# A change to a kernel

A Trainium2 kernel in raw Bass. Each change is traced through the code before it is run; then its result is given, and at the end why.

## The inputs

From the reference program:

~~~python
D_MODEL = 1024
BATCH = 1
SEQ = 128
DEPTH = 1
DEC_BATCH = 1
DEC_SEQ = 1024
PAST_LEN = 128
GRID_W = 64
N_HEADS = 16
HEAD_DIM = 64
D_RWKV = N_HEADS * HEAD_DIM
D_CONV = D_MODEL
CONV_W = 3
D_DECAY_LORA = 64
D_AAA_LORA = 64
D_GATE_LORA = 128
D_FF = 4 * D_MODEL
N_BRANCH = 2
D_IN_PROJ = 3 * D_RWKV + 2 * D_DECAY_LORA + 2 * D_AAA_LORA + D_GATE_LORA + 3 * D_CONV + N_BRANCH * D_MODEL
EPS = 1e-6
LNX_EPS = 64e-5
kernel_name = 'bidir_rwkv7_shortconv_flow_step'
_drawn_inputs = setup_inputs
def setup_inputs(seed: int = 0) -> dict:
    key = jax.random.key(seed)
    ks = jax.random.split(key, 32)
    def nrm(i, shape, scale):
        return scale * jax.random.normal(ks[i], shape, dtype=jnp.float32)
    st_shape = (DEC_BATCH, DEPTH, N_HEADS, HEAD_DIM, HEAD_DIM)
    return {
        'x_prompt': nrm(0, (BATCH, SEQ, D_MODEL), 1.0),
        'x_sample': nrm(1, (DEC_BATCH, DEC_SEQ, D_MODEL), 1.0),
        'state_rwkv_fwd': nrm(2, st_shape, 0.5),
        'state_rwkv_bwd': nrm(3, st_shape, 0.5),
        'c': nrm(4, (DEC_BATCH, D_MODEL), 1.0),
        'c_ctx': nrm(5, (D_MODEL,), 1.0),
        'norm1_g': 1.0 + nrm(6, (DEPTH, D_MODEL), 0.05),
        'norm2_g': 1.0 + nrm(7, (DEPTH, D_MODEL), 0.05),
        'w_ada': nrm(8, (DEPTH, D_MODEL, 6 * D_MODEL), 0.5 * D_MODEL ** -0.5),
        'b_ada': nrm(9, (DEPTH, 6 * D_MODEL), 0.02),
        'w_in': nrm(10, (DEPTH, D_MODEL, D_IN_PROJ), D_MODEL ** -0.5),
        'w0': -1.0 + nrm(11, (DEPTH, 2, D_RWKV), 0.3),
        'w2': nrm(12, (DEPTH, 2, D_DECAY_LORA, D_RWKV), 0.1),
        'a0': nrm(13, (DEPTH, 2, D_RWKV), 0.1),
        'a2': nrm(14, (DEPTH, 2, D_AAA_LORA, D_RWKV), 0.5 * D_AAA_LORA ** -0.5),
        'g2': nrm(15, (DEPTH, D_GATE_LORA, D_RWKV), D_GATE_LORA ** -0.5),
        'k_k': 0.85 + nrm(16, (DEPTH, D_RWKV), 0.05),
        'k_a': 1.0 + nrm(17, (DEPTH, D_RWKV), 0.05),
        'r_k': nrm(18, (DEPTH, N_HEADS, HEAD_DIM), 0.1),
        'lnx_w': 1.0 + nrm(19, (DEPTH, D_RWKV), 0.05),
        'lnx_b': nrm(20, (DEPTH, D_RWKV), 0.02),
        'conv_w': nrm(21, (DEPTH, CONV_W, D_CONV), CONV_W ** -0.5),
        'w_pa': nrm(22, (DEPTH, D_RWKV, D_MODEL), D_RWKV ** -0.5),
        'w_pb': nrm(23, (DEPTH, D_CONV, D_MODEL), D_CONV ** -0.5),
        'w_o': nrm(24, (DEPTH, D_MODEL, D_MODEL), D_MODEL ** -0.5),
        'w_ff1': nrm(25, (DEPTH, D_MODEL, D_FF), D_MODEL ** -0.5),
        'w_ff2': nrm(26, (DEPTH, D_FF, D_MODEL), D_FF ** -0.5),
        'final_norm_g': 1.0 + nrm(27, (D_MODEL,), 0.05),
    }
def setup_inputs(seed=0):
    import zlib
    import numpy as np
    out = dict(_drawn_inputs(seed))
    spreads = {}
    factors = {'state_rwkv_fwd': 8.0,
     'state_rwkv_bwd': 8.0,
     'k_k': 22.925,
     'lnx_w': 8.0,
     'lnx_b': 42.744,
     'norm2_g': 3.048}
    for name, (base, spread) in spreads.items():
        noise = np.random.default_rng([zlib.crc32(name.encode()), seed]).standard_normal(out[name].shape)
        drawn = base * np.exp(spread * noise) if base else spread * noise
        out[name] = __import__('jax').numpy.asarray(drawn.astype(out[name].dtype))
    for name, factor in factors.items():
        out[name] = (out[name] * factor).astype(out[name].dtype)
    return out
~~~

## The kernel

This version passes the check below. Parts that the changes do not touch are left out, as marked.

~~~python
from contextlib import ExitStack
import concourse.bass as bass
from concourse import mybir
F32 = mybir.dt.float32
BF16 = mybir.dt.bfloat16
F32R = mybir.dt.float32r
ALU = mybir.AluOpType
ACT = mybir.ActivationFunctionType
P = 128
D = 1024
KT = D // P
LAT, CTX = 1024, 128
T = LAT + CTX
G = 3
GN = T // G
C = 128
NC_LAT = LAT // C
NC = T // C
PAIRS = 8
HD = 64
ROW = 64
FFE = 8
HB = 4
WAVE = 6
RING = 4
LEVELS = 6
# ... lines 27 to 45 left out
N_BRANCH = KT
# ... lines 47 to 49 left out
PL_G2, PL_W, PL_B, PL_ST = 0, 128, 129, 130
PL = PL_ST + 2 * HD
# ... lines 52 to 63 left out
class Fills:
# ... lines 65 to 69 left out
        self.at = {x: n for n, x in enumerate(order)}
# ... lines 71 to 75 left out
    def bank(self, p, name, cg):
# ... lines 77 to 89 left out
UNITS = PAIRS * NC
SETS = 5
LOADS = 5
TOKS = 4
# ... lines 94 to 103 stand in the diff
        return []
    if j > 4:
        return [(p, FIN_ORDER[j - 5], NC * p + j - 5)]
    return [(p - 1, FIN_ORDER[4 + j], NC * (p - 1) + 4 + j)] if p else []
TAIL = [(PAIRS - 1, FIN_ORDER[i], NC * (PAIRS - 1) + i) for i in range(4, NC)]
class Chain:
    def __init__(self, eng, sem):
        self.eng, self.sem, self.n = eng, sem, 0
    def step(self, ins):
        ins.then_inc(self.sem, 1)
        self.n += 1
    def settle(self):
        self.eng.wait_ge(self.sem, self.n)
def flow_step(nc, xs, xp, wblocks, pack, packl, vecs, csil_in, consts, gfin, y_out, yp_out, st_out):
    ctx = ExitStack()
    with ctx:
        def sem(name):
            return ctx.enter_context(nc.semaphore(name))
        def scratch(name, shape):
            return nc.dram_tensor(name, shape, F32, kind="Internal").ap()
# ... lines 124 to 133 stand in the diff
        wsp = [[sb(ctx, f"wsp{x}{q}", [P, KT, P], F32R) for x in range(2)] for q in range(2)]
        ident = sb(ctx, "ident", [P, P])
        bones = sb(ctx, "bones", [P, P])
        ones = sb(ctx, "ones", [P, P])
        sel = sb(ctx, "sel", [P, 2])
# ... lines 139 to 153 left out
        gmask = sb(pair_st, "gmask", [P, 2, 4 * P], BF16)
        trimc = sb(pair_st, "trimc", [P, 9, 2, HD], BF16)
        gl = sb(pair_st, "gl", [P, T])
        emid = sb(pair_st, "emid", [P, PAIRS, 2, NC])
        gstep = sb(pair_st, "gstep", [P, PAIRS, 2, NC])
# ... lines 159 to 179 left out
        sc = ExitStack()
        gmat = [sb(sc, f"gmat{q}", [P, 2, 2, 4, P]) for q in range(SETS)]
        xt = sb(sc, "xt", [P, 4, 2, HD])
        ltc = [sb(sc, f"ltc{q}", [P, 2, HD]) for q in range(3)]
# ... lines 184 to 197 stand in the diff
        pl = [sb(sc, f"pl{q}", [P, PL]) for q in range(2)]
        sc.close()
# ... lines 200 to 239 left out
        names = """mul1_ok x_in held_in cst_in mask_in pro_full pro_act pro_dve xt_out0 xt_out1 cst_ok ss_ok rs_a1 xnrm_ok csil_a csil_ok ada1_full
            mrow1_ok mt1_full xlo_dve xlo_pool wsplit_hi wsplit_lo gl_ok pk_in half_ok fill_full kksq_ok logw_ok lw_ok kf_ok exp_ok op_ok kd_ok prod_ok conv_ok bon_ok
# ... lines 242 to 248 stand in the diff
        S = {n: ctx.enter_context(nc.semaphore(n)) for n in names}
        w_full = [ctx.enter_context(nc.semaphore(f"w_full{s}")) for s in range(RING)]
        bon_in = [ctx.enter_context(nc.semaphore(f"bon_in{s}")) for s in range(5)]
        u_in = [ctx.enter_context(nc.semaphore(f"u_in{s}")) for s in range(LOADS)]
        ev = {e: ctx.enter_context(nc.semaphore(f"emptied_by_{e}")) for e in "AD"}
# ... lines 254 to 263 left out
        halves_of = [slice(0, HD), slice(HD, P)]
        def at_level(s, i):
            both = [(v, lev) for v, lev in ((s + 2, i), (s + 1, 3 + i)) if 0 <= v < UNITS]
            return sorted(both, key=lambda x: x[0] % 2)
        def round_of(s, i):
            return 3 * (s + 2) + i
        def sums(n):
            return min(n, 3 * UNITS + 2)
        def place_of(v):
            return 2 * (v % 2) + v // 2 % 2
# ... lines 274 to 279 left out
        def levels_of(both):
            at = [lev for v, lev in both]
            if len(at) == 2 and at[1] < at[0]:
                at[1] += LEVELS
            return pick(at)
        def a3(x):
            return x.rearrange("p (c t) -> p c t", t=C)
        block = ctx.enter_context(nc.Block())
        @block.sync
        def _(sp):
# ... lines 290 to 346 left out
            def unit_in(v):
                p, j = divmod(v, NC)
                q = v % LOADS
                if j == 0:
# ... lines 351 to 357 stand in the diff
            def pl_load(p):
                if p >= 2:
                    sp.wait_ge(S["xa_ok"], NC * (p - 1))
                sp.dma_start(pl[p % 2][:], packl[p]).then_inc(S[f"pl_in{p % 2}"], 16)
            def bonus_in(p, c, n):
                if n >= 5:
                    sp.wait_ge(S["xa_ok"], n - 4)
                sp.dma_start(fbon[:, n % 5, :], bon_d[p, :, c * C:(c + 1) * C]).then_inc(bon_in[n % 5], 16)
            for n in ("ar00", "ar01", "ar10", "ar11", "bk00", "bk01", "bk10", "bk11", "v"):
                sp.wait_ge(S["so_" + n], 16 * PAIRS)
# ... lines 368 to 375 left out
            for s in range(UNITS):
# ... lines 377 to 386 left out
                for q, c, n in finals(s - 1):
                    sp.wait_ge(S["xa_ok"], n + 1)
                    sp.dma_start(xa_d[q, :, c * C:(c + 1) * C], yf[q % 2][:, c * C:(c + 1) * C]).then_inc(S[f"xa_out{q % 2}"], 16)
                if j == 5 and 1 <= p < PAIRS - 1:
                    pl_load(p + 1)
                if (p, j) == (PAIRS - 1, 2):
# ... lines 393 to 399 stand in the diff
                bonus_in(q, c, n)
            for q, c, n in finals(UNITS - 1) + TAIL:
                sp.wait_ge(S["xa_ok"], n + 1)
                sp.dma_start(xa_d[q, :, c * C:(c + 1) * C], yf[q % 2][:, c * C:(c + 1) * C]).then_inc(S[f"xa_out{q % 2}"], 16)
# ... lines 404 to 408 left out
        def _(pool):
# ... lines 410 to 423 left out
            for s in range(2, N_DENSE):
                split_low(s)
# ... lines 426 to 432 stand in the diff
                    GT(m1t[v % 2][:], ltc[q][:], two(m1c[:]), ALU.mult).then_inc(S["m1_ok"], 1)
                else:
                    GT(lm[v % 2][part - 1][:], ltc[q][:], two(offm[:, part - 1, :]), ALU.mult).then_inc(S[f"lm{part - 1}_ok"], 1)
            def trimmed(s, i):
                both, n = at_level(s, i), round_of(s, i)
                if n:
                    pool.wait_ge(S["xt_ok"], sums(n))
                    pool.wait_ge(S["p1_full"], n)
                if i == 0 and there(s + 2):
                    pool.wait_ge(S["xt0_ok"], s + 3)
# ... lines 443 to 449 left out
            def there(v):
                return 0 <= v < UNITS
# ... lines 452 to 472 left out
            def gate_load(w):
                src = gb_d[w] if w < N_BRANCH else ga_d[w - N_BRANCH]
# ... lines 475 to 509 left out
        def _(pe):
            def mm(out, lhsT, rhs, start, stop):
                return nc.tensor.matmul(out, lhsT, rhs, start=start, stop=stop)
# ... lines 513 to 590 left out
            for p in range(PAIRS):
                pe.wait_ge(S["pk_in"], 16 * p + 16)
                for name, cg in LOW_RANK:
                    d = int(name[1])
                    ds = slice(d * HD, (d + 1) * HD)
                    at, src = (PK_W2, wl) if name[0] == "w" else (PK_A2, al)
                    o = free_bank(p, name, cg)
                    mm(o[:, :GN], pk[ds, at + d * P:at + (d + 1) * P], src[ds, cols(cg)], True, True).then_inc(S["fill_full"], 1)
                for name in AFTER:
# ... lines 600 to 607 left out
                    else:
                        pe.wait_ge(ev["A"], FL.emptied(p, "v")[1])
                        for cg in range(G):
                            o = free_bank(p, name, cg)
                            for i in range(G):
                                t = G * cg + i
                                ins = nc.tensor.transpose(o[:, i * P:(i + 1) * P], vf[:, t * C:(t + 1) * C], ident[:])
                            ins.then_inc(S["fill_full"], 1)
            for e in "AD":
                pe.wait_ge(ev[e], max(n for x, n in FL.count if x == e))
            def gram(v, d):
# ... lines 619 to 644 stand in the diff
                ins.then_inc(S["x0_full"], 1)
            def turn(s, i):
                both, n = at_level(s, i), round_of(s, i)
                if n:
                    pe.wait_ge(S["xt_ok"], sums(n))
                if i == 0 and there(s):
                    pe.wait_ge(S["tt_ok"], s + 1)
                if i == 0 and there(s + 2):
# ... lines 653 to 659 stand in the diff
                for v, lev in both:
                    if lev < LEVELS - 1:
                        pe.wait_ge(S[f"lm{lev}_ok"], v + 1)
                pe.wait_ge(S["xtb_ok"], n + 1)
# ... lines 664 to 670 stand in the diff
                            if lev < LEVELS - 1:
                                ins = mm(inv[halves_of[h], i, to], lm[v % 2][lev][b, h, :], xtb[b, x, h, :], True, True)
                            else:
                                ins = mm(inv[halves_of[h], i, to], gmat[v % SETS][b, 1 - i, h, 0, other], xtb[b, x, h, :], True, True)
                ins.then_inc(S["p1_full"], 1)
            def right(s, i):
                both, n = at_level(s, i), round_of(s, i)
# ... lines 678 to 748 stand in the diff
                modulation_tiles(banks[3], w, S["ada_full"])
            def modulation_turned(g):
# ... lines 751 to 756 left out
            def there(v):
                return 0 <= v < UNITS
            for s in range(-4, UNITS):
                p, j = divmod(s, NC)
                for i in range(3):
# ... lines 762 to 764 left out
                    if i == 0 and there(s + 3):
                        gram(s + 3, 1)
                    if i == 1 and there(s + 3):
                        token_major(s + 3)
                    if i == 2 and there(s + 4):
# ... lines 770 to 783 stand in the diff
                    if i == 0 and there(s) and j == 4:
                        pe.wait_ge(S["ada_ok"], p + 1)
# ... lines 786 to 789 left out
                    if there(s) and j == 2 and i == 2:
# ... lines 791 to 797 stand in the diff
            for x in finals(UNITS - 1):
# ... lines 799 to 805 stand in the diff
                variance(*x)
            pe.wait_ge(S["xa_ok"], UNITS)
# ... lines 808 to 880 left out
        def _(act):
# ... lines 882 to 947 left out
            for p in range(PAIRS):
# ... lines 949 to 994 left out
                empty(p, "zb", lambda cg: cv[:, cols(cg)], ACT.Tanh, scale=0.5)
# ... lines 996 to 1024 stand in the diff
            def squares_of(p, c, n):
                act.wait_ge(S["yc_ok"], n + 1)
                A(fsq[:, n % 5, :], yf[p % 2][:, c * C:(c + 1) * C], ACT.Square).then_inc(S["ysq_ok"], 1)
            def deviation(p, c, n):
                act.wait_ge(S["var_full"], n + 1)
                if n >= 5:
                    act.wait_ge(S["xa_ok"], n - 4)
                A(fstd[:, n % 5, :], place(n), ACT.Sqrt, scale=1.0 / HD, bias=eps_t[:, 1:2]).then_inc(S["std_ok"], 1)
            def there(v):
                return 0 <= v < UNITS
            act.wait_ge(S["zero_ok"], 1)
# ... lines 1036 to 1056 stand in the diff
                    if there(s) and j == 3 and i == 0:
                        act.wait_ge(S["ada_full"], 4 * p + 4)
# ... lines 1059 to 1065 stand in the diff
            for x in TAIL:
                deviation(*x)
            def high(b, it=0, per=0, before=0):
# ... lines 1069 to 1072 left out
                A(wsp[b % 2][0][:], ring[slot][:], ACT.Copy).then_inc(S["wh_ok"], 1)
            act.wait_ge(S["xa_ok"], UNITS)
# ... lines 1075 to 1131 left out
        def _(dve):
            V = nc.vector
            ch = Chain(dve, S["dve_chain"])
            mul, add, sub = ALU.mult, ALU.add, ALU.subtract
            stt = V.scalar_tensor_tensor
# ... lines 1137 to 1282 left out
            for n in ("ar00", "ar01", "ar10", "ar11", "bk00", "bk01", "bk10", "bk11", "v"):
                dve.wait_ge(S["so_" + n], 16 * PAIRS)
            dve.wait_ge(S["fill_full"], FL.full(PAIRS - 1, "zb"))
            for e in "AD":
# ... lines 1287 to 1300 stand in the diff
            def turned(s, i):
# ... lines 1302 to 1351 stand in the diff
                    return banks[2][:, k * P:(k + 1) * P]
                return banks[(0, 4, 2)[k] + i // 4][:, (i % 4) * P:(i % 4 + 1) * P]
            def centred(p, c, n):
                dve.wait_ge(S["mu_full"], n + 1)
                y = yf[p % 2][:, c * C:(c + 1) * C]
                stt(y, place(n, 0), -1.0 / HD, y, mul, add).then_inc(S["yc_ok"], 1)
            def scaled(p, c, n):
# ... lines 1359 to 1368 left out
                dve.wait_ge(S["gate_full"], n + 1)
                stt(y, y, pl[p % 2][:, PL_B:PL_B + 1], place(n, 2), add, mul).then_inc(S["xa_ok"], 1)
            def there(v):
                return 0 <= v < UNITS
            first_state(0)
            for s in range(-4, UNITS):
                p, j = divmod(s, NC)
                for i in range(3):
# ... lines 1377 to 1411 stand in the diff
            for x in TAIL:
                centred(*x)
            dve.wait_ge(S["gate_full"], UNITS)
# ... lines 1415 to 1427 left out
            for x, (raw, hi, lo) in enumerate(((xb, xb_hi, xb_lo), (xa, xa_hi, xa_lo))):
# ... lines 1429 to 1431 left out
                for m in range(KT):
                    w = N_BRANCH * x + m
                    dve.wait_ge(S[f"gt_in{w % 4}"], 16 * (w // 4 + 1))
                    for cg in range(G):
                        n = G * w + cg
                        dve.wait_ge(S["o_full"], n + 1)
                        part = mix_raw[:, m, cols(cg)]
# ... lines 1439 to 1481 left out
            with dve.Fori(0, FFE) as i:
                for n in range(G * HB):
                    bank = banks[(n_ff + n) % WAVE][:, :GN]
# ... lines 1485 to 1520 left out
    for lev in range(LEVELS):
# ... lines 1522 to 1558 left out
        first = {"r": 0, "k": 8, "v": 16, "cb": 27, "cc": 35, "ch": 43, "za": 51, "zb": 59}
# ... lines 1560 to 1593 left out
    ins = [nc.dram_tensor(n, a.shape, mybir.dt.from_np(a.dtype), kind="ExternalInput").ap() for n, a in arrays.items()]
# ... lines 1595 to 1600 left out
~~~

## The check

Each version is built for the chip and then run in the instruction-level simulator with its race detector on. The run must end, and the outputs must be finite and agree with the reference within bounds. A version can fail by a data race, a semaphore race, a deadlock, NaN or inf, wrong values, a read of memory that it has not written, or a refusal by the build. The simulator fills memory that was never written with NaN and refuses most reads of bytes that still belong to an earlier tile.

## Change 1, to the kernel above

~~~diff
--- before.py
+++ after.py
@@ -94,10 +94,15 @@
 FIN_ORDER = [3, 4, 2, 5, 1, 6, 0, 7, 8]
 def chunk(d, j):
     return j if d == 0 or j == NC_LAT else NC_LAT - 1 - j
-def first_there(d, j):
-    return j < NC_LAT // 2 or (j == NC_LAT and d == 0)
-def arrivals(u, d, first):
-    return sum(1 for v in range(u + 1) for e in range(2) if first_there(e, v % NC) == first and (v < u or e <= d))
+def y_by_act(j):
+    return j < NC_LAT // 2 or j == NC_LAT
+def y_seen(u):
+    p, j = divmod(u, NC)
+    if y_by_act(j):
+        return "ya_ok", 5 * p + (j + 1 if j < NC_LAT else 5)
+    return "yd_ok", 4 * p + j - 3
+def y_place(d, j):
+    return 0 if j == NC_LAT else d if j < NC_LAT // 2 else 1 - d
 def finals(s):
     p, j = divmod(s, NC)
     if s < 0 or s >= UNITS:
@@ -124,10 +129,12 @@
         xt_d, xa_d, xb_d, ga_d, gb_d, bon_d = (scratch(n, [KT, P, T]) for n in ("xt_d", "xa_d", "xb_d", "ga_d", "gb_d", "bon_d"))
         op_d = scratch("op_d", [PAIRS, 2, NC, P, 4, C])
         v_d = scratch("v_d", [PAIRS, NC, P, P])
-        banks = [ctx.enter_context(nc.psum_tensor(f"bank{i}", [P, 512], F32)) for i in range(4)]
+        gbank = ctx.enter_context(nc.psum_tensor("gbank", [P, 2, 512], F32))
+        banks = [gbank[:, 0, :], gbank[:, 1, :]]
+        banks += [ctx.enter_context(nc.psum_tensor(f"bank{i}", [P, 512], F32)) for i in range(2, 4)]
         inv = ctx.enter_context(nc.psum_tensor("inv", [P, 2, 512], F32))
-        banks += [inv[:, 0, :], inv[:, 1, :]]
-        banks += [ctx.enter_context(nc.psum_tensor(f"bank{i}", [P, 512], F32)) for i in range(6, 8)]
+        ser = ctx.enter_context(nc.psum_tensor("ser", [P, 2, 512], F32))
+        banks += [inv[:, 0, :], inv[:, 1, :], ser[:, 0, :], ser[:, 1, :]]
         def sb(st, name, shape, dt=F32):
             return st.enter_context(nc.sbuf_tensor(name, shape, dt))
         ring = [sb(ctx, f"ring{s}", [P, KT, P]) for s in range(RING)]
@@ -184,14 +191,15 @@
         lm = [[sb(sc, f"lm{q}{lev}", [P, 2, HD]) for lev in range(LEVELS - 1)] for q in range(2)]
         m1t = [sb(sc, f"m1t{q}", [P, 2, HD]) for q in range(2)]
         tc, xtb, p1 = (sb(sc, n, [P, 2, 2, HD]) for n in ("tc", "xtb", "p1"))
-        ur = [sb(sc, f"ur{d}", [P, P]) for d in range(2)]
-        up = [sb(sc, f"up{d}", [P, P]) for d in range(2)]
+        ur = sb(sc, "ur", [P, 2, 2, HD])
+        up = sb(sc, "up", [P, 2, 2, HD])
+        stg = sb(sc, "stg", [P, 2, HD])
         sfin = sb(sc, "sfin", [P, 2, HD])
         ub = [sb(sc, f"ub{q}", [P, 2, 4, C]) for q in range(LOADS)]
         vb = [sb(sc, f"vb{q}", [P, 2, P]) for q in range(LOADS)]
-        tok = [sb(sc, f"tok{q}", [P, 2, 2, P]) for q in range(TOKS)]
+        tok = [sb(sc, f"tok{q}", [P, 2, 4, HD]) for q in range(TOKS)]
         tt = [sb(sc, f"tt{q}", [P, 2, 2, P]) for q in range(2)]
-        state = [[sb(sc, f"state{d}{q}", [P, P]) for q in range(2)] for d in range(2)]
+        state = [[sb(sc, f"state{d}{q}", [P, HD]) for q in range(2)] for d in range(2)]
         yf = [sb(sc, f"yf{q}", [P, T]) for q in range(2)]
         fbon, fsq, fstd = (sb(sc, n, [P, 5, C]) for n in ("fbon", "fsq", "fstd"))
         mrow = sb(sc, "mrow", [P, MG])
@@ -242,7 +250,7 @@
             so_ar00 so_ar01 so_ar10 so_ar11 so_bk00 so_bk01 so_bk10 so_bk11 so_v so_f xb_out ga_out gb_out
             gram_full gram_ok m1_ok x0_full tok_full tok_ok xt0_ok lm0_ok lm1_ok lm2_ok lm3_ok lm4_ok tri_ok zero_ok
             tr_full tc_ok p1_full p1_ok dt_full xt_ok tt_ok xtb_ok
-            ur_full ur_ok u_full u_ok sy_full s_ok0 s_ok1 ya_ok yd_ok sf_ok sf_out pl_in0 pl_in1
+            ur_full ur_ok u_full u_ok s_full y_full s_ok ya_ok yd_ok sf_ok sf_out pl_in0 pl_in1
             mu_full yc_ok ysq_ok var_full std_ok gate_full xa_ok xa_out0 xa_out1 ada_full mrow_ok mt_full ada_ok
             dve_chain pool_chain a_in b_in gt_in0 gt_in1 gt_in2 gt_in3 xh_ok xl_ok xt_in0 xt_in1 wh_ok wl_ok o_full o_free raw_ok hi_ok mix_ok sq_ok acc_ok
             sum_full rs_a2 xs_ok raw2_ok n2hi_ok n2_ok hsq_ok hhi_ok h_ok fin_full fin_sq fin_sum fin_std fin_free fin_out gf_in""".split()
@@ -351,7 +359,7 @@
                     for n in ("ar00", "ar01", "ar10", "ar11", "bk00", "bk01", "bk10", "bk11", "v"):
                         sp.wait_ge(S["so_" + n], 16 * (p + 1))
                 if v >= LOADS:
-                    sp.wait_ge(S["sy_full"], 2 * (v - LOADS) + 2)
+                    sp.wait_ge(S["y_full"], v - LOADS + 1)
                 for d in range(2):
                     sp.dma_start(ub[q][:, d, :, :], op_d[p, d, chunk(d, j)]).then_inc(u_in[q], 16)
                     sp.dma_start(vb[q][:, d, :], v_d[p, chunk(d, j)]).then_inc(u_in[q], 16)
@@ -393,7 +401,7 @@
                     for k in range(KT):
                         sp.dma_start(xb[:, k, :], xb_d[k]).then_inc(S["b_in"], 16)
                 if j == NC_LAT:
-                    sp.wait_ge(S["sf_ok"], 4 * p + 4)
+                    sp.wait_ge(S["sf_ok"], 2 * p + 2)
                     for d in range(2):
                         sp.dma_start(st_out[d, p], sfin[:, d, :]).then_inc(S["sf_out"], 16)
             for q, c, n in TAIL:
@@ -426,7 +434,7 @@
             def start_inverse(v, part):
                 q, g = v % 3, gmat[v % SETS]
                 if part == 0:
-                    pool.wait_ge(S["gram_ok"], 4 * v + 4)
+                    pool.wait_ge(S["gram_ok"], 2 * v + 2)
                     for b in halves_of:
                         ch.step(GT(ltc[q][b, :, :], g[b, 0, :, 0, b], g[b, 1, :, 0, b], ALU.add))
                         ch.settle()
@@ -619,26 +627,31 @@
                 q = v % LOADS
                 if d == 0:
                     pe.wait_ge(u_in[q], 64 * (v // LOADS + 1))
-                if 2 * v + d:
-                    pe.wait_ge(S["gram_ok"], 4 * v + 2 * d)
+                if d:
+                    pe.wait_ge(S["gram_ok"], 2 * v + 1)
+                elif v:
+                    pe.wait_ge(S["tok_ok"], v)
                 for at, still, moving in ((slice(0, P), 0, slice(2, 3)), (slice(P, 2 * P), 2, slice(1, 2)), (slice(2 * P, 4 * P), 3, slice(0, 2))):
                     for h in range(2):
-                        hs = slice(h * HD, (h + 1) * HD)
-                        ins = mm(banks[h][:, at], ub[q][hs, d, still, :], ub[q][hs, d, moving, :].rearrange("p a t -> p (a t)"), True, True)
+                        hs = halves_of[h]
+                        for b in halves_of:
+                            ins = mm(banks[h][b, at], ub[q][hs, d, still, b], ub[q][hs, d, moving, :].rearrange("p a t -> p (a t)"), True, True)
                 ins.then_inc(S["gram_full"], 1)
             def token_major(v):
+                pe.wait_ge(S["gram_ok"], 2 * v + 2)
+                for y in range(4):
+                    for h in range(2):
+                        hs = halves_of[h]
+                        for b in halves_of:
+                            ins = mm(banks[h][b, y * HD:(y + 1) * HD], ub[v % LOADS][hs, y // 2, 2 + y % 2, b], ident[hs, hs], True, True)
+                ins.then_inc(S["tok_full"], 1)
+            def first_turn(v):
+                pe.wait_ge(S["m1_ok"], v + 1)
                 if v:
                     pe.wait_ge(S["xt0_ok"], v)
                 p, j = divmod(v - 3, NC)
                 if p >= 0 and j == 3:
                     pe.wait_ge(S["mrow_ok"], p + 1)
-                for d in range(2):
-                    for x in range(2):
-                        ins = nc.tensor.transpose(banks[3][:, (2 * d + x) * P:(2 * d + x + 1) * P], ub[v % LOADS][:, d, 2 + x, :], ident[:])
-                ins.then_inc(S["tok_full"], 1)
-            def first_turn(v):
-                pe.wait_ge(S["m1_ok"], v + 1)
-                pe.wait_ge(S["tok_ok"], v + 1)
                 for h in range(2):
                     for b in halves_of:
                         ins = mm(banks[3][b, h * HD:(h + 1) * HD], m1t[v % 2][b, h, :], ident[b, b], True, True)
@@ -653,7 +666,10 @@
                     pe.wait_ge(S["xt0_ok"], s + 3)
                 for v, lev in both:
                     x = v % 2
-                    ins = nc.tensor.transpose(inv[:, 0, x * P:(x + 1) * P], xt[:, place_of(v), :, :].rearrange("p h t -> p (h t)"), ident[:])
+                    for h in range(2):
+                        for i in range(2):
+                            b = halves_of[i]
+                            ins = mm(inv[halves_of[h], i, x * HD:(x + 1) * HD], xt[b, place_of(v), h, :], ident[b, b], True, True)
                 ins.then_inc(S["tr_full"], 1)
             def left(s, i):
                 both, n = at_level(s, i), round_of(s, i)
@@ -664,7 +680,7 @@
                 pe.wait_ge(S["tc_ok"], n + 1)
                 for v, lev in both:
                     x = v % 2
-                    to = slice(2 * P + x * HD, 2 * P + (x + 1) * HD)
+                    to = slice(P + x * HD, P + (x + 1) * HD)
                     for h in range(2):
                         for i in range(2):
                             b, other = halves_of[i], halves_of[1 - i]
@@ -678,71 +694,100 @@
                 pe.wait_ge(S["p1_ok"], n + 1)
                 for v, lev in both:
                     x = v % 2
-                    to = slice(3 * P + x * HD, 3 * P + (x + 1) * HD)
+                    to = slice(2 * P + x * HD, 2 * P + (x + 1) * HD)
                     for h in range(2):
                         for i in range(2):
                             b = halves_of[h]
                             ins = mm(inv[halves_of[i], h, to], tc[b, x, i, :], p1[b, i if lev < LEVELS - 1 else 1 - i, x, :], True, True)
                 ins.then_inc(S["dt_full"], 1)
-            def serial_ur(u, d):
-                (p, j), q, g = divmod(u, NC), u % LOADS, gmat[u % SETS]
-                o = banks[6 + d][:, 0:P]
+            def serial_free(u):
+                p, j = divmod(u, NC)
                 if u:
-                    first = first_there(d, (u - 1) % NC)
-                    pe.wait_ge(S["ya_ok" if first else "yd_ok"], arrivals(u - 1, d, first))
+                    name, n = y_seen(u - 1)
+                    pe.wait_ge(S[name], n)
                 if j == 0 and p:
-                    pe.wait_ge(S["sf_ok"], 4 * (p - 1) + 2 * d + 2)
+                    pe.wait_ge(S["sf_ok"], 2 * p)
+            def ur_state(u):
+                (p, j), q = divmod(u, NC), u % LOADS
+                serial_free(u)
                 if j < NC_LAT:
-                    pe.wait_ge(S[f"s_ok{d}"], NC_LAT * p + j + 1)
-                    mm(o, ub[q][:, d, 0, :], state[d][j % 2][:], True, False)
-                for h in range(2):
-                    hs = slice(h * HD, (h + 1) * HD)
-                    ins = mm(o[:, hs], g[:, d, h, 2, :], vb[q][:, d, hs], j == NC_LAT, j == NC_LAT or h == 1)
+                    pe.wait_ge(S["s_ok"], 2 * (NC_LAT * p + j + 1))
+                    for d in range(2):
+                        for h in range(2):
+                            hs = halves_of[h]
+                            for b in halves_of:
+                                mm(ser[b, h, d * HD:(d + 1) * HD], ub[q][hs, d, 0, b], state[d][j % 2][hs, :], d == 0, False)
+            def serial_ur(u):
+                j, q, g = u % NC, u % LOADS, gmat[u % SETS]
+                for d in range(2):
+                    for h in range(2):
+                        for b in halves_of:
+                            ins = mm(ser[b, h, d * HD:(d + 1) * HD], g[:, d, h, 2, b], vb[q][:, d, halves_of[h]], j == NC_LAT and d == 0, d == 1)
                 ins.then_inc(S["ur_full"], 1)
-            def serial_u(u, d):
+            def serial_u(u):
                 pe.wait_ge(S["tri_ok"], 4 * u + 4)
                 pe.wait_ge(S["tt_ok"], u + 1)
-                pe.wait_ge(S["ur_ok"], 2 * u + d + 1)
-                o = banks[6 + d][:, P:2 * P]
-                for h in range(2):
-                    hs = slice(h * HD, (h + 1) * HD)
-                    ins = mm(o[:, hs], tt[u % 2][:, d, h, :], ur[d][:, hs], True, True)
+                pe.wait_ge(S["ur_ok"], u + 1)
+                for d in range(2):
+                    for h in range(2):
+                        for b in halves_of:
+                            ins = mm(ser[b, h, P + d * HD:P + (d + 1) * HD], tt[u % 2][:, d, h, b], ur[:, h, d, :], True, True)
                 ins.then_inc(S["u_full"], 1)
-            def serial_sy(u, d):
-                (p, j), q, g = divmod(u, NC), u % LOADS, gmat[u % SETS]
-                pe.wait_ge(S["u_ok"], 2 * u + d + 1)
+            def y_at(j, d):
+                return slice((2 + y_place(d, j)) * P, (3 + y_place(d, j)) * P)
+            def y_state(u):
+                j, q = u % NC, u % LOADS
+                pe.wait_ge(S["u_ok"], u + 1)
+                if j < NC_LAT:
+                    for d in range(2):
+                        for hs in halves_of:
+                            mm(ser[hs, 1, y_at(j, d)], state[d][j % 2][hs, :], ub[q][hs, d, 1, :], d == 0, False)
+            def serial_s(u):
+                j, q = u % NC, u % LOADS
                 pe.wait_ge(S["tok_ok"], u + 1)
                 if j != NC_LAT - 1:
-                    o = banks[6 + d][:, 2 * P:3 * P]
-                    mm(o, tok[u % TOKS][:, d, 0, :], up[d][:], True, False)
-                    mm(o, tok[u % TOKS][:, d, 1, :], vb[q][:, d, :], False, True)
-                o = banks[6 + d][:, 3 * P:4 * P]
-                if j < NC_LAT:
-                    mm(o, state[d][j % 2][:], ub[q][:, d, 1, :], True, False)
-                for x, (src, part) in enumerate(((up[d], 1), (vb[q][:, d, :], 3))):
-                    for h in range(2):
-                        hs = slice(h * HD, (h + 1) * HD)
-                        ins = mm(o[hs, :], src[:, hs], g[:, d, h, part, :], j == NC_LAT and x == 0, x == 1)
-                ins.then_inc(S["sy_full"], 1)
+                    for d in range(2):
+                        for x in range(2):
+                            for h in range(2):
+                                hs = halves_of[h]
+                                ins = mm(ser[hs, 0, 2 * P + d * HD:2 * P + (d + 1) * HD], tok[u % TOKS][:, h, 2 * d + x, :],
+                                         vb[q][:, d, hs] if x else up[:, h, d, :], x == 0, x == 1)
+                    ins.then_inc(S["s_full"], 1)
+            def serial_y(u):
+                j, q, g = u % NC, u % LOADS, gmat[u % SETS]
+                for x, part in enumerate((1, 3)):
+                    for d in range(2):
+                        for h in range(2):
+                            hs = halves_of[h]
+                            first = j == NC_LAT and x == 0 and d == 0
+                            last = x == 1 and d == 1
+                            ins = mm(ser[hs, 1, y_at(j, d)], vb[q][:, d, hs] if x else up[:, h, d, :], g[:, d, h, part, :], first, last)
+                ins.then_inc(S["y_full"], 1)
             def place(n, k):
                 i = n - TAIL[0][2]
                 if i < 0:
                     return banks[2][:, k * P:(k + 1) * P]
                 return banks[(0, 4, 2)[k] + i // 4][:, (i % 4) * P:(i % 4 + 1) * P]
             def mean(p, c, n):
-                j, d = next((j, d) for j in range(NC) for d in range(2) if chunk(d, j) == c and not first_there(d, j))
-                pe.wait_ge(S["yd_ok"], arrivals(NC * p + j, d, False))
+                name, seen = y_seen(NC * p + (max(c, NC_LAT - 1 - c) if c < NC_LAT else NC_LAT))
+                pe.wait_ge(S[name], seen)
                 if 0 < n < TAIL[0][2]:
                     pe.wait_ge(S["xa_ok"], n)
-                mm(place(n, 0), bones[:], yf[p % 2][:, c * C:(c + 1) * C], True, True).then_inc(S["mu_full"], 1)
+                for hs in halves_of:
+                    ins = mm(place(n, 0)[hs, :], bones[hs, hs], yf[p % 2][hs, c * C:(c + 1) * C], True, True)
+                ins.then_inc(S["mu_full"], 1)
             def variance(p, c, n):
                 pe.wait_ge(S["ysq_ok"], n + 1)
-                mm(place(n, 1), bones[:], fsq[:, n % 5, :], True, True).then_inc(S["var_full"], 1)
+                for hs in halves_of:
+                    ins = mm(place(n, 1)[hs, :], bones[hs, hs], fsq[hs, n % 5, :], True, True)
+                ins.then_inc(S["var_full"], 1)
             def gate(p, c, n):
                 pe.wait_ge(S[f"pl_in{p % 2}"], 16 * (p // 2 + 1))
                 if n < TAIL[0][2]:
                     pe.wait_ge(S["yc_ok"], n + 1)
-                mm(place(n, 2), pl[p % 2][:, PL_G2:PL_G2 + P], gl[:, c * C:(c + 1) * C], True, True).then_inc(S["gate_full"], 1)
+                for b in halves_of:
+                    ins = mm(place(n, 2)[b, :], pl[p % 2][:, PL_G2 + b.start:PL_G2 + b.stop], gl[:, c * C:(c + 1) * C], True, True)
+                ins.then_inc(S["gate_full"], 1)
             def modulation(g):
                 w = [weights(N_MOD0 + 4 * g + x)[:, :, :].rearrange("p k o -> p (k o)") for x in range(4)]
                 pe.wait_ge(S["xt0_ok"], min(NC * g + 6, UNITS))
@@ -770,14 +815,18 @@
                         gram(s + 4, 0)
                     if i == 2 and there(s + 3):
                         first_turn(s + 3)
+                    if i == 0 and there(s):
+                        ur_state(s)
+                    if i == 2 and there(s):
+                        y_state(s)
                     if inverses:
                         left(s, i)
                     if there(s):
-                        (serial_ur, serial_u, serial_sy)[i](s, 0)
+                        (serial_ur, serial_u, serial_s)[i](s)
                     if inverses:
                         right(s, i)
-                    if there(s):
-                        (serial_ur, serial_u, serial_sy)[i](s, 1)
+                    if i == 2 and there(s):
+                        serial_y(s)
                     for x in finals(s):
                         if i == 1:
                             mean(*x)
@@ -791,7 +840,7 @@
                         modulation(p)
                     if there(s) and j == 3 and i == 2:
                         modulation_turned(p)
-            pe.wait_ge(S["gram_ok"], 4 * UNITS)
+            pe.wait_ge(S["tok_ok"], UNITS)
             for x in TAIL:
                 mean(*x)
             pe.wait_ge(S["tt_ok"], UNITS)
@@ -799,7 +848,7 @@
                 gate(*x)
                 variance(*x)
             pe.wait_ge(S["xa_ok"], TAIL[0][2])
-            pe.wait_ge(S["tok_ok"], UNITS)
+            pe.wait_ge(S["xt0_ok"], UNITS)
             for x in TAIL:
                 gate(*x)
             for x in TAIL:
@@ -996,29 +1045,35 @@
                 next_split(p, "zb")
             def tokens(v):
                 act.wait_ge(S["tok_full"], v + 1)
-                A(tok[v % TOKS][:].rearrange("p d x c -> p (d x c)"), banks[3][:, :], ACT.Copy).then_inc(S["tok_ok"], 1)
+                A(tok[v % TOKS][:].rearrange("p h y c -> p h (y c)"), gbank[:, :, 0:4 * HD], ACT.Copy).then_inc(S["tok_ok"], 1)
             def product_out(s, i):
                 both, n = at_level(s, i), round_of(s, i)
                 act.wait_ge(S["p1_full"], n + 1)
                 x = streams(both)
-                A(p1[:, :, x, :].rearrange("p i s t -> p i (s t)"), inv[:, :, 2 * P + x.start * HD:2 * P + x.stop * HD], ACT.Copy).then_inc(S["p1_ok"], 1)
-            def ur_out(u, d):
-                act.wait_ge(S["ur_full"], 2 * u + d + 1)
-                A(ur[d][:], banks[6 + d][:, 0:P], ACT.Copy).then_inc(S["ur_ok"], 1)
-            def u_out(u, d):
-                act.wait_ge(S["u_full"], 2 * u + d + 1)
-                A(up[d][:], banks[6 + d][:, P:2 * P], ACT.Copy).then_inc(S["u_ok"], 1)
-            def y_out_first(u, d):
+                A(p1[:, :, x, :].rearrange("p i s t -> p i (s t)"), inv[:, :, P + x.start * HD:P + x.stop * HD], ACT.Copy).then_inc(S["p1_ok"], 1)
+            def last_blocks(v, n):
+                a, b = halves_of
+                at = slice(2 * P + v % 2 * HD, 2 * P + (v % 2 + 1) * HD)
+                act.wait_ge(S["xt_ok"], sums(n + 1))
+                act.wait_ge(S["dt_full"], n + 1)
+                A(tt[v % 2][a, 0, :, b], inv[a, :, at], ACT.Copy)
+                A(tt[v % 2][b, 1, :, a], inv[b, :, at], ACT.Copy).then_inc(S["tt_ok"], 1)
+            def ur_out(u):
+                act.wait_ge(S["ur_full"], u + 1)
+                A(ur[:].rearrange("p h d t -> p h (d t)"), ser[:, :, 0:P], ACT.Copy).then_inc(S["ur_ok"], 1)
+            def u_out(u):
+                act.wait_ge(S["u_full"], u + 1)
+                A(up[:].rearrange("p h d t -> p h (d t)"), ser[:, :, P:2 * P], ACT.Copy).then_inc(S["u_ok"], 1)
+            def y_out(u):
                 p, j = divmod(u, NC)
-                if first_there(d, j):
-                    if j < NC_LAT:
-                        act.wait_ge(S[f"s_ok{d}"], NC_LAT * p + j + 2)
-                    else:
-                        act.wait_ge(S["sf_ok"], 4 * p + 2 * d + 2)
+                if y_by_act(j):
+                    act.wait_ge(S["y_full"], u + 1)
                     if p >= 2:
                         act.wait_ge(S[f"xa_out{p % 2}"], 16 * NC * (p // 2))
-                    c = chunk(d, j)
-                    A(yf[p % 2][:, c * C:(c + 1) * C], banks[6 + d][:, 3 * P:4 * P], ACT.Copy).then_inc(S["ya_ok"], 1)
+                    y = a3(yf[p % 2][:])
+                    y = y[:, j:NC_LAT - j:NC_LAT - 1 - 2 * j, :] if j < NC_LAT else y[:, j:j + 1, :]
+                    n = y.shape[1]
+                    A(y, ser[:, 1, 2 * P:(2 + n) * P].rearrange("p (n t) -> p n t", t=P), ACT.Copy).then_inc(S["ya_ok"], 1)
             def place(n):
                 i = n - TAIL[0][2]
                 return banks[2][:, P:2 * P] if i < 0 else banks[4 + i // 4][:, (i % 4) * P:(i % 4 + 1) * P]
@@ -1036,21 +1091,19 @@
             for s in range(-4, UNITS):
                 p, j = divmod(s, NC)
                 for i in range(3):
+                    if i == 0 and there(s - 1):
+                        y_out(s - 1)
                     if at_level(s, i):
                         product_out(s, i)
-                    if i == 0 and there(s - 1):
-                        y_out_first(s - 1, 1)
-                    if there(s):
-                        if i < 2:
-                            for d in range(2):
-                                (ur_out, u_out)[i](s, d)
-                        else:
-                            y_out_first(s, 0)
                     if i == 1 and there(s + 3):
                         tokens(s + 3)
+                    if there(s) and i < 2:
+                        (ur_out, u_out)[i](s)
                     for x in finals(s):
                         if i == 2:
                             squares_of(*x)
+                    if i == 2 and there(s + 1):
+                        last_blocks(s + 1, round_of(s, i))
                     for x in finals(s - 1):
                         if i == 0:
                             deviation(*x)
@@ -1059,7 +1112,7 @@
                         A(mrow[:], banks[3][:, :], ACT.Copy).then_inc(S["mrow_ok"], 1)
             for x in finals(UNITS - 1):
                 deviation(*x)
-            y_out_first(UNITS - 1, 1)
+            y_out(UNITS - 1)
             for x in TAIL:
                 squares_of(*x)
             act.wait_ge(S["var_full"], UNITS)
@@ -1287,14 +1340,14 @@
                 dve.wait_ge(ev[e], max(n for x, n in FL.count if x == e))
             for n in ("so_f", "ga_out", "gb_out", "xb_out"):
                 dve.wait_ge(S[n], 16 * PAIRS)
-            for x in tt + [x for y in state for x in y][1:]:
-                ch.step(V.memset(x[:], 0.0))
-            V.memset(state[0][0][:], 0.0).then_inc(S["zero_ok"], 1)
+            ch.step(V.memset(tt[0][:], 0.0))
+            V.memset(tt[1][:], 0.0).then_inc(S["zero_ok"], 1)
             dve.wait_ge(S["zero_ok"], 1)
             ch.settle()
-            def gram(v, d, h):
+            def gram(v, d):
                 dve.wait_ge(S["gram_full"], 2 * v + d + 1)
-                V.tensor_tensor(gmat[v % SETS][:, d, h, :, :].rearrange("p x t -> p (x t)"), banks[h][:, :], gmask[:, d, :], mul).then_inc(S["gram_ok"], 1)
+                V.tensor_tensor(gmat[v % SETS][:, d, :, :, :].rearrange("p h x t -> p h (x t)"), gbank[:, :, :],
+                                gmask[:, d:d + 1, :].to_broadcast([P, 2, 4 * P]), mul).then_inc(S["gram_ok"], 1)
             def first_sum(v):
                 dve.wait_ge(S["x0_full"], v + 1)
                 V.tensor_tensor(xt[:, place_of(v), :, :], heads(banks[3][:, 0:P]), two(i64[:]), add).then_inc(S["xt0_ok"], 1)
@@ -1302,50 +1355,51 @@
                 both, n = at_level(s, i), round_of(s, i)
                 dve.wait_ge(S["tr_full"], n + 1)
                 x = streams(both)
-                V.tensor_tensor(tc[:, x, :, :].rearrange("p s i t -> p s (i t)"), inv[:, 0, x.start * P:x.stop * P].rearrange("p (s t) -> p s t", t=P),
-                                trimc[:, levels_of(both), :, :].rearrange("p l i t -> p l (i t)"), mul).then_inc(S["tc_ok"], 1)
+                V.tensor_tensor(tc[:, x, :, :], inv[:, :, x.start * HD:x.stop * HD].rearrange("p i (s t) -> p s i t", t=HD),
+                                trimc[:, levels_of(both), :, :], mul).then_inc(S["tc_ok"], 1)
             def summed(s, i):
                 n = round_of(s, i)
                 dve.wait_ge(S["dt_full"], n + 1)
                 more = [(v, lev) for v, lev in at_level(s, i) if lev < LEVELS - 1]
                 if more:
                     x = streams(more)
-                    o = inv[:, :, 3 * P + x.start * HD:3 * P + x.stop * HD].rearrange("p h (s t) -> p s h t", t=HD)
+                    o = inv[:, :, 2 * P + x.start * HD:2 * P + x.stop * HD].rearrange("p h (s t) -> p s h t", t=HD)
                     V.tensor_tensor(xt_of(more), o, xt_of(more), add).then_inc(S["xt_ok"], 1)
-                for v, lev in at_level(s, i):
-                    if lev == LEVELS - 1:
-                        a, b = halves_of
-                        at = slice(3 * P + v % 2 * HD, 3 * P + (v % 2 + 1) * HD)
-                        V.tensor_copy(tt[v % 2][a, 0, :, b], inv[a, :, at])
-                        V.tensor_copy(tt[v % 2][b, 1, :, a], inv[b, :, at]).then_inc(S["tt_ok"], 1)
             def first_state(p):
                 dve.wait_ge(S[f"pl_in{p % 2}"], 16 * (p // 2 + 1))
                 for d in range(2):
                     c = chunk(d, 0)
-                    for h in range(2):
-                        hs = slice(h * HD, (h + 1) * HD)
-                        ins = V.tensor_scalar(state[d][0][hs, hs], pl[p % 2][hs, PL_ST + d * HD:PL_ST + (d + 1) * HD], emid[hs, p, d, c:c + 1], None, mul)
-                    ins.then_inc(S[f"s_ok{d}"], 1)
-            def states(u, d):
+                    V.tensor_scalar(state[d][0][:], pl[p % 2][:, PL_ST + d * HD:PL_ST + (d + 1) * HD], emid[:, p, d, c:c + 1], None, mul).then_inc(S["s_ok"], 1)
+            def carried(u):
                 p, j = divmod(u, NC)
-                c = chunk(d, j)
-                dve.wait_ge(S["sy_full"], 2 * u + d + 1)
-                o = banks[6 + d][:, 2 * P:3 * P]
                 if j < NC_LAT - 1:
-                    new = state[d][1 - j % 2]
-                    ch.step(V.tensor_tensor(new[:], o, state[d][j % 2][:], add))
+                    dve.wait_ge(S["s_ok"], 2 * (NC_LAT * p + j + 1))
+                    for d in range(2):
+                        c = chunk(d, j)
+                        ch.step(V.tensor_scalar(stg[:, d, :], state[d][j % 2][:], gstep[:, p, d, c:c + 1], None, mul))
+            def states(u):
+                p, j = divmod(u, NC)
+                if j == NC_LAT - 1:
+                    return
+                dve.wait_ge(S["s_full"], NC_LAT * p + min(j, NC_LAT - 1) + 1)
+                if j < NC_LAT:
                     ch.settle()
-                    stt(new[:], new[:], gstep[:, p, d, c:c + 1], bones[:], mul, mul).then_inc(S[f"s_ok{d}"], 1)
-                elif j == NC_LAT:
-                    if p:
-                        dve.wait_ge(S["sf_out"], 32 * p)
-                    for h in range(2):
-                        hs = slice(h * HD, (h + 1) * HD)
-                        V.tensor_scalar(sfin[hs, d, :], o[hs, h * HD:(h + 1) * HD], emid[hs, p, d, c:c + 1], None, mul).then_inc(S["sf_ok"], 1)
-                if not first_there(d, j):
-                    dve.wait_ge(S["ya_ok"], arrivals(u, d, True))
-                    y = yf[p % 2][:, c * C:(c + 1) * C]
-                    V.tensor_tensor(y, banks[6 + d][:, 3 * P:4 * P], y, add).then_inc(S["yd_ok"], 1)
+                elif p:
+                    dve.wait_ge(S["sf_out"], 32 * p)
+                for d in range(2):
+                    c = chunk(d, j)
+                    o = ser[:, 0, 2 * P + d * HD:2 * P + (d + 1) * HD]
+                    if j < NC_LAT:
+                        stt(state[d][1 - j % 2][:], o, gstep[:, p, d, c:c + 1], stg[:, d, :], mul, add).then_inc(S["s_ok"], 1)
+                    else:
+                        V.tensor_scalar(sfin[:, d, :], o, emid[:, p, d, c:c + 1], None, mul).then_inc(S["sf_ok"], 1)
+            def y_add(u):
+                p, j = divmod(u, NC)
+                if not y_by_act(j):
+                    dve.wait_ge(S["y_full"], u + 1)
+                    dve.wait_ge(S["ya_ok"], 5 * p + 4)
+                    y = a3(yf[p % 2][:])[:, NC_LAT - 1 - j:j + 1:2 * j + 1 - NC_LAT, :]
+                    V.tensor_tensor(y, ser[:, 1, 2 * P:4 * P].rearrange("p (n t) -> p n t", t=P), y, add).then_inc(S["yd_ok"], 1)
             def place(n, k):
                 i = n - TAIL[0][2]
                 if i < 0:
@@ -1377,35 +1431,31 @@
                     if at_level(s, i):
                         turned(s, i)
                     if i == 0 and there(s - 1):
-                        states(s - 1, 1)
+                        y_add(s - 1)
                     if i == 0 and there(s + 3):
-                        gram(s + 3, 1, 0)
-                    if i == 2 and there(s + 4):
-                        gram(s + 4, 0, 0)
-                    if i == 0 and there(s + 3):
-                        gram(s + 3, 1, 1)
-                    if i == 2 and there(s + 4):
-                        gram(s + 4, 0, 1)
-                    if i == 2 and there(s + 3):
-                        first_sum(s + 3)
+                        gram(s + 3, 1)
                     if i == 1:
                         for x in finals(s - 1):
                             scaled(*x)
+                        if there(s):
+                            carried(s)
                     if i == 2:
                         for x in finals(s):
                             centred(*x)
+                        if there(s + 4):
+                            gram(s + 4, 0)
+                        if there(s + 3):
+                            first_sum(s + 3)
                     if at_level(s, i):
                         summed(s, i)
-                    if i == 2:
-                        if there(s):
-                            states(s, 0)
-                            if j == NC_LAT and p + 1 < PAIRS:
-                                first_state(p + 1)
+                    if i == 2 and there(s):
+                        states(s)
+                        if j == NC_LAT and p + 1 < PAIRS:
+                            first_state(p + 1)
                     if there(s) and j == 4 and i == 0:
                         dve.wait_ge(S["mt_full"], p + 1)
                         V.tensor_tensor(mods[:, 4 * p + 16:4 * p + 20, :], banks[2][:, 3 * P:3 * P + 8].rearrange("p (b c) -> p b c", c=2),
                                         bc(vec[:, 4 * p + 16:4 * p + 20], 2), add).then_inc(S["ada_ok"], 1)
-            states(UNITS - 1, 1)
             for x in finals(UNITS - 1):
                 scaled(*x)
             dve.wait_ge(S["mu_full"], UNITS)
~~~

### Trace

1. Hunks in order.
- Helpers: `y_by_act`, `y_seen`, `y_place` replace `first_there` and `arrivals`.
- PSUM: `gbank` (banks 0-1), `inv` (4-5) and `ser` (6-7).
- SBUF: `ur`, `up`, `tok` reshaped, `state` halved to `[P, HD]`, `stg` added.
- Semaphores: `s_full`, `y_full`, `s_ok` replace `sy_full`, `s_ok0`, `s_ok1`.
- SP: waits on `y_full` and `sf_ok` 2p+2. Pool: `gram_ok` 2v+2.
- PE: half-sized matmuls; token products in `gbank`; the inverse's columns repacked; the serial part does both directions at once; means, variances and gates split by half; tail waits changed.
- ACT: `last_blocks` and `y_out` are new; `ur_out` and `u_out` are merged.
- DVE: one `gram` per direction, `carried`, `states`, `y_add`; fewer memsets.

2. PSUM and SBUF space. 2+1+1+2+2 = 8 banks. `tok` stays at 2048 B a slot, `ur` and `up` keep 1024 B in total each, `state` loses 4*256 B and `stg` adds 512 B. Space shrinks.

3. Gram banks. Can PE overwrite a read in flight? `gram(v,0)` waits for `tok_ok` v, so `tokens(v-1)` has read. `gram(v,1)` waits for `gram_ok` 2v+1, and `token_major(v)` for 2v+2. DVE gives exactly two increments per unit, (v,0) at i=2 and (v,1) at the next i=0, the same order as PE. For v=0 the values are 1, then 2. ACT and DVE never read `gbank` together, since `token_major` lies between them. Row half h goes to bank h, so different row tiles never share a bank here.

4. Token contents. `tok[:, h, 2d+x, :]` gets `ub[hs, d, 2+x, b]` transposed through `ident[hs, hs]`, and `serial_s` reads `2 * d + x`. They match. Slot v%4 is rewritten at s=v-3, whose `token_major` follows `serial_s(v-4)` on PE; matmuls complete in order.

5. Inverse. Columns are now transpose 0:128, `p1` 128:256, `dt` 256:384. `turned`, `product_out`, `summed` and `last_blocks` read those offsets. `turn` writes `inv[halves_of[h], i, ...]` from row half i into bank i, the same values as the full transpose. `turned` takes a p,s,i,t view with three free dimensions, as `summed` already does.

6. `last_blocks` moved to ACT. Could it collide with DVE in `inv`, or with the next `turn`? It waits for `xt_ok` `sums(n + 1)`. At s=-1, i=2, n=5 and the wait is 6, so DVE has finished. At s=70, n=218: both the sum count and the wait stop at 3*72+2=218, and DVE's `summed` reads nothing that round. PE's next write is `turn(s+1, 0)`, which waits for `tt_ok` s+2, given by this copy. At the end `pe.wait_ge(S["tt_ok"], UNITS)` covers the variances in banks 4-5. The zero halves of `tt` precede ACT through `zero_ok`. WAR on `tt[v % 2]`: `serial_u(v-2)` precedes the awaited `dt_full`.

7. `ser` written bits. `ur_state` starts only on d=0; that clears the whole bank's bits on those quadrants, so d=1 overwrites and `serial_ur` adds. The two h sit in different banks. At j=8 `serial_ur` starts on d=0 itself. `y_state` starts d=0 on each half, d=1 overwrites, and `serial_y` adds. Between them `serial_s` touches only bank 6. Its d=1 start clears bits of the finished d=0 sum. At j=8 both directions share place 0, with one start at x=0, d=0 for each half, so they sum.
The Trainium skill's PSUM page describes precisely this clearing over bank by written quadrants.

8. `ser` collisions. `ur_out` reads both banks; `serial_u` waits for `ur_ok`. `u_out` reads both; `y_state` waits for `u_ok`. Then DVE `states` reads bank 6 while PE writes bank 7 and ACT `y_out` or DVE `y_add` reads bank 7. Is bank 6 free before `ur_state(u+1)`? For j+1 up to 7, `s_ok` 2*(8p+j+2) arrives after both reads. Unit j=7 reads no state sum, so j=8 has nothing pending. For the next pair `sf_ok` 2p covers the final sums. Bank 7 is covered by `y_seen(u-1)`: j=3 gives `ya_ok` 5p+4, j=4 gives `yd_ok` 4p+1, j=7 gives 4p+4, j=8 gives `ya_ok` 5p+5. `y_state` row halves write different quadrants, so row tiles do not clash.

9. State values. `s_ok` counts 2 from `first_state` and 2 for j=0..6, 16 a pair; the waits use 2*(8p+j+1). `s_full` rises for j=0..6 and 8; `min(j, 7)+1` gives 7 at j=6 and 8 at j=8. Old: (o+state)*gstep masked to diagonal blocks. New: o*gstep + state*gstep, diagonal blocks only. These are equal apart from rounding. `stg` is written with `ch.step`, and `states` settles before reading it; `carried` waits for `s_ok` before reading `state`. `state[d][1 - j % 2]` was last read by `y_state(u-1)`, or at j=0 of a later pair by `y_state(u-2)`, before `s_full(u)`. No zero fill is needed, as `first_state` covers all 128 partitions by 64 columns.

10. Outputs y. j=0 on ACT: slice 0:8:7 gives chunks 0,7, places d=0,1. j=3: 3:5:1 gives 3,4. On DVE j=4: 3:5:1, place 1-d puts chunk 3 (d=1) first. j=7: 0:8:7. Each slice has two elements, matching `(2+n)*P`. `y_add` waits for `ya_ok` 5p+4, all four first halves. `mean` for c waits for unit max(c,7-c), or 8: c=3 waits for j=4, while `finals` calls it at j=5.

11. Input slots. `unit_in(v)` waits for `y_full` v-4; `serial_y(v-5)` is the last PE reader of `vb`, `serial_s` and the readers of `ub`, `y_state` among them, coming before it. `gmat` slot v%5 is rewritten after `gram_full` of v, which PE issues after `serial_y(v-5)`. `up` is rewritten after `u_full(u)`, later than `serial_y(u-1)`.

12. Bank 3. `first_turn(v)` waits for `xt0_ok` v, and at s with j=3 for `mrow_ok` p+1. `modulation(p)` follows `first_turn(9p+5)` and waits for `xt0_ok` 9p+6. At the tail, `xt0_ok` 72 precedes the bank 3 gates and `tok_ok` 72 the bank 0-1 means. The body of `modulation_turned` is left out; its callers' order is kept.

13. Deadlock. At i=0: after PE `turn` and `gram(s+3,1)`, `ur_state` needs ACT `y_out(s-1)`, which is first on ACT, or DVE `y_add(s-1)`, which needs only issued work. At i=1: ACT `product_out`, `tokens`, `u_out` match PE `token_major`, `left`, `serial_u`; `right` needs only `p1_ok`. At i=2: DVE `centred` needs the mean of i=1, then `gram`, `first_sum`, `summed`, `states`; PE supplies `gram`, `first_turn`, `left`, `serial_s`, `right` in that order. ACT `squares_of` precedes `last_blocks`, whose `dt_full` precedes PE's `variance`. No cycle appears. After the loop `y_out(71)` needs an issued `y_full`, and no DVE addition is owed at j=8.

14. Operands. `gram` and `tokens` read two adjacent banks in one instruction, which the skill's advanced-details page allows on trn2. `y_add` takes one PSUM input, and `states` takes one PSUM tensor plus an SBUF scalar. The halves start at partitions 0 and 64.

15. Weighing. No fault was reached. The riskiest access is ACT's read of `inv` in `last_blocks`; the waits on `sums(n + 1)` and, on PE, `pe.wait_ge(S["tt_ok"], s + 1)` close it. The shared start flags in `ser` follow from the bank-wide clear. Remaining doubt lies in stepped slices and omitted lines. The forecast is a pass.

Verdict before the run: it passes the check (chance of passing: 82 in 100).

### Result

The version deadlocked.

~~~text
DeadlockException: Deadlock detected!
simulate(): machine quiescent with 15 timeline(s) still parked — deadlock:
  Core 0: ACT waits for PE, PE waits for ACT.
  The program has branches, so an instruction said to be still to come may never run.
  Core 0: ACT is stuck at I-29894 (EventSemaphore, just before kernel.py:1087): var_full (Sem188) is 66 and must be >= 67. PE I-24010 (Matmult, kernel.py:520) would add 1, but comes 6 instructions after I-24001, where PE is stuck; 5 more instructions would add to it.
  Core 0: PE is stuck at I-24001 (Matmult, kernel.py:520): ya_ok (Sem179) is 39 and must be >= 40. ACT I-29898 (Activation, kernel.py:1076) would add 1, but comes 3 instructions after I-29894, where ACT is stuck.
  Core 0: DVE is stuck at I-34063 (Reciprocal, kernel.py:1415): std_ok (Sem189) is 66 and must be >= 67. ACT I-29895 (Activation, kernel.py:1087) would add 1, but comes 1 instruction after I-29894, where ACT is stuck; 5 more instructions would add to it.
  Core 0: PL is stuck at I-3458 (EventSemaphore, just before kernel.py:486): xa_ok (Sem191) is 66 and must be >= 72. DVE I-34072 (TensorScalarPtr, kernel.py:1424) would add 1, but comes 5 instructions after I-34063, where DVE is stuck
~~~

## Trying a fix

After its loop ACT waits in `deviation` for `var_full` 67, the variance of n = 66 from `finals(71)`. PE would issue that variance only after all TAIL means. The last mean is chunk 8, for which `y_seen(71)` returns `ya_ok` 5*7+5 = 40, and PE is stuck there at 39. The fortieth increment comes from `y_out(UNITS - 1)`, which ACT issues after `deviation`, so each engine waits for the other. DVE's `std_ok` 67 and Pool's `xa_ok` 72 follow from this. The old y_out_first(71, 0) ran inside the loop, and DVE's states(71, 1) completed the chunk; the change put the whole output in `y_out(UNITS - 1)` after `deviation`. A repair must issue it first, as the loop does with `y_out(s - 1)`. Moving ACT's call leaves PE's bank order alone.

~~~diff
--- before.py
+++ after.py
@@ -1111,7 +1111,7 @@
                         act.wait_ge(S["ada_full"], 4 * p + 4)
                         A(mrow[:], banks[3][:, :], ACT.Copy).then_inc(S["mrow_ok"], 1)
+            y_out(UNITS - 1)
             for x in finals(UNITS - 1):
                 deviation(*x)
-            y_out(UNITS - 1)
             for x in TAIL:
                 squares_of(*x)
~~~

`y_out(71)` needs only `y_full` 72, which PE's loop supplies, and an `xa_out1` count that earlier units of the pair already awaited. It then raises `ya_ok` to 40, so PE finishes the TAIL means and issues variance 66. The counts stay the same, and `squares_of` for TAIL still follows `deviation`, which protects the reused `fsq` slot. No space is added. The remaining risk is a fault in the tail or later phases that the deadlock hid. Chance of passing: 89 in 100.

The patched version passed the check.

The pass confirms that `y_out(71)` has all it needs before `deviation`, and that no further fault lay behind the deadlock under this check; the patched version was not run on a chip. The patch cures the fault by order alone and adds no wait. The try says that a repair must issue `y_out(71)` first, which is too strict: by the printed code, PE could instead issue the gate and the variance of n = 66 ahead of the mean of chunk 8, and the cycle would be broken as well (not run).

## Why change 1 failed

The rule that decides the case is that an in-order engine must issue an increment ahead of any wait that can end only after that increment. It comes from the code and the message. The Trainium skill's page on debugging hangs names unsatisfiable semaphore waits as a cause of kernel hangs, so a chip would hang too (not run). Before the change, `y_out_first(s, 0)` and `states(UNITS - 1, 1)` both came ahead of the waits at the tail.

The trace in hindsight. Step 13 went wrong. It states "After the loop `y_out(71)` needs an issued `y_full`", which is true, but assumes that ACT reaches that call. It never sets ACT's own order after the loop against PE's order there, so its "No cycle appears" is false. Step 10 had already noted that chunk 8 waits for unit 8, and step 8 had the value `ya_ok` 5p+5, so the wait could have been traced to its producer.

The trailing call looked harmless because its predecessor was: `first_there(1, 8)` is false, so `y_out_first(UNITS - 1, 1)` did nothing. The change turned that empty call into a producer that PE needs, in the same place. Step 15's "No fault was reached" falls with step 13.

To carry over. When a change moves an increment from inside a loop to the code after it, list each engine's instructions after the loop in order, and check that no wait in front of the moved increment depends on an engine that is itself waiting for it.
